# A change to a kernel

A Trainium2 kernel in Tile. Each change is traced through the code before it is run; then its result is given, and at the end why.

## The inputs

From the reference program:

~~~python
D_MODEL = 1024
BATCH = 1
SEQ = 256
DEPTH = 1
SSM_EXPAND = 2
SSM_D_INNER = SSM_EXPAND * D_MODEL
SSM_HEAD_DIM = 64
SSM_HEADS = SSM_D_INNER // SSM_HEAD_DIM
SSM_GROUPS = 4
SSM_HPG = SSM_HEADS // SSM_GROUPS
SSM_STATE = 128
SSM_CONV = 4
SSM_CHUNK = 128
SSM_CONV_DIM = SSM_D_INNER + 2 * SSM_GROUPS * SSM_STATE
NSA_HEADS = 16
NSA_HEAD_DIM = 64
NSA_WIDTH = NSA_HEADS * NSA_HEAD_DIM
NSA_KV_GROUPS = 2
NSA_HPG = NSA_HEADS // NSA_KV_GROUPS
NSA_KV_WIDTH = NSA_KV_GROUPS * NSA_HEAD_DIM
CMP_BLOCK = 32
CMP_STRIDE = 16
CMP_HIDDEN = 256
SEL_BLOCK = 64
SEL_TOPK = 4
WINDOW = 512
NSA_QBLOCK = 64
ROPE_THETA = 10000.0
MOE_GROUPS = 4
EXPERTS_PER_GROUP = 8
N_EXPERTS = MOE_GROUPS * EXPERTS_PER_GROUP
EXPERT_TOPK = 2
EXPERT_HIDDEN = 256
NORM_EPS = 1e-6
IN_SIZES = (SSM_D_INNER, SSM_CONV_DIM, SSM_HEADS, NSA_WIDTH, NSA_KV_WIDTH, NSA_KV_WIDTH, NSA_KV_WIDTH, NSA_KV_WIDTH, NSA_KV_WIDTH, NSA_KV_WIDTH, 3 * NSA_HEADS, D_MODEL, D_MODEL)
~~~

The reference program's inputs, by name, type and shape:

~~~text
x: float32 [1, 256, 1024]
c: float32 [1, 1024]
positions: int32 [1, 256]
w_ada: float32 [1, 1024, 6144]
b_ada: float32 [1, 6144]
norm1_g: float32 [1, 1024]
w_in: float32 [1, 1024, 9040]
conv_w: float32 [1, 4, 3072]
conv_b: float32 [1, 3072]
dt_bias: float32 [1, 32]
a_log: float32 [1, 32]
d_skip: float32 [1, 32]
ssm_norm_g: float32 [1, 2048]
w_ssm_out: float32 [1, 2048, 1024]
cmp_pe_k: float32 [1, 32, 64]
cmp_w1_k: float32 [1, 2048, 256]
cmp_w2_k: float32 [1, 256, 64]
cmp_pe_v: float32 [1, 32, 64]
cmp_w1_v: float32 [1, 2048, 256]
cmp_w2_v: float32 [1, 256, 64]
w_nsa_out: float32 [1, 1024, 1024]
w_o: float32 [1, 1024, 1024]
norm2_g: float32 [1, 1024]
w_router_group: float32 [1, 1024, 4]
b_router_group: float32 [1, 4]
w_router_expert: float32 [1, 1024, 32]
b_router_expert: float32 [1, 32]
w_exp_gate: float32 [1, 32, 1024, 256]
w_exp_up: float32 [1, 32, 1024, 256]
w_exp_down: float32 [1, 32, 256, 1024]
final_g: float32 [1024]
~~~

## The kernel

This version passes the check below. Parts that the changes do not touch are left out, as marked.

~~~python
from contextlib import ExitStack
from itertools import chain
import concourse.bass as bass
import concourse.tile as tile
from concourse import mybir
from concourse._compat import with_exitstack
F32 = mybir.dt.float32
F32R = mybir.dt.float32r
BF16 = mybir.dt.bfloat16
I32 = mybir.dt.int32
AF = mybir.ActivationFunctionType
OP = mybir.AluOpType
AX = mybir.AxisListType
PSUM = bass.MemoryType.PSUM
DRAM = bass.MemoryType.DRAM
D = 1024
# ... lines 17 to 21 left out
NE = 32
CAP = 32
NP0 = 12
NSLOT, NXTRA = 19, 4
WARM, WARMN = 1, 8
WN = 128
WARM0 = 6
WARM1 = 14
WARM2 = 1
# ... lines 31 to 48 left out
def R(ap):
    return ap.bitcast(F32R)
@with_exitstack
def tile_hybrid_block(ctx: ExitStack, tc: tile.TileContext, x, c, positions, w_ada, b_ada, norm1_g, w_in, conv_w,
                      conv_b, dt_bias, a_log, d_skip, ssm_norm_g, w_ssm_out, cmp_pe_k, cmp_w1_k, cmp_w2_k, cmp_pe_v,
                      cmp_w1_v, cmp_w2_v, w_nsa_out, w_o, norm2_g, w_router_group, b_router_group, w_router_expert,
                      b_router_expert, w_exp_gate, w_exp_up, w_exp_down, final_g, out, dbg=None):
    nc = tc.nc
    PE, V, A, G, SP = nc.tensor, nc.vector, nc.scalar, nc.gpsimd, nc.sync
# ... lines 58 to 60 left out
    psp = ctx.enter_context(tc.tile_pool(name="psp", bufs=1, space=PSUM))
# ... lines 62 to 64 left out
    csp = phase.enter_context(tc.tile_pool(name="csp", bufs=1))
    wk = phase.enter_context(tc.tile_pool(name="wk", bufs=1))
    def ps(b, name):
        return psp.tile([128, 512], F32, tag=f"b{b}", name=name)
    def work(shape, tag, name, bufs=1, dt=F32):
        return wk.tile(shape, dt, tag=tag, bufs=bufs, name=name)
    def const(shape, name, dt=F32):
        return csp.tile(shape, dt, name=name)
    def lasting(shape, name, dt=F32):
        return cst.tile(shape, dt, name=name)
    def stt(o, a, s, b, op0, op1):
        return V.scalar_tensor_tensor(o, a, s, b, op0=op0, op1=op1)
    def tt(o, a, b, op):
        return V.tensor_tensor(o, a, b, op=op)
    def ts(o, a, s1, op0, s2=None, op1=None):
        if op1 is None:
            return V.tensor_scalar(o, a, s1, None, op0=op0)
        return V.tensor_scalar(o, a, s1, s2, op0=op0, op1=op1)
    def warm(b, n):
        for _ in range(n):
            w = box["warm"]
            mm(b[:, 0:w.shape[1]], ident, w, True, True)
    def mm(o, l, r, start, stop):
        return PE.matmul(o, l, r, start=start, stop=stop)
    def dram(ap, off, dims):
        return bass.AP(tensor=ap.tensor, offset=ap.offset + off, ap=dims)
# ... lines 91 to 93 left out
    def mark(label):
        if "_marks" in dbg:
            dbg["_marks"].append((label, int(nc.get_next_instruction_name().split("-")[1])))
    free = [f"s{i}" for i in range(NSLOT)]
    tag_of, held, stream, box = {}, {}, [], {}
    st = {"keep": 0, "next": 0, "split": 0}
    def slot(name):
        tag = free.pop(0)
        tag_of[name] = tag
        return (big if tag[0] == "s" else box["xtra"]).tile([128, 2048], F32, tag=tag, name=name)
    def load_next():
        name, emit = stream[st["next"]]
        held[name] = slot(name)
# ... lines 107 to 114 left out
    def release(*names):
        for name in names:
            free.append(tag_of.pop(name))
            held.pop(name, None)
        pump()
# ... lines 120 to 124 left out
        def f(t):
            tv = t.rearrange("p (k n) -> p k n", k=8)
            for j in range(2):
                SP.dma_start(tv[:, :, j * 128:(j + 1) * 128],
                             dram(w_ada, j * 1024 + k * 128, [[6144, 128], [6144 * 128, 8], [1, 128]]))
        return f
    def ld(w, width, c0, n, k0=0, nk=8):
        def f(t):
            SP.dma_start(t[:, 0:nk * n].rearrange("p (k n) -> p k n", k=nk),
                         dram(w, c0 + k0 * 128 * width, [[width, 128], [width * 128, nk], [1, n]]))
        return f
    def ld_rows(w, e, pieces=1):
        def f(t):
            n = 2048 // pieces
            for j in range(pieces):
                SP.dma_start(t[:, j * n:(j + 1) * n], dram(w, e * D * 256 + j * n, [[2048, 128], [1, n]]))
# ... lines 141 to 144 left out
    for cb in range(4):
# ... lines 146 to 181 left out
    def split(src, shape, behind=None):
        h = wsp.tile([128, 1024], F32R, tag="wh", bufs=3, name="wh")[:, 0:shape[0] * shape[1]]
# ... lines 184 to 187 left out
            l = wsp.tile([128, 1024], F32R, tag="wl", bufs=2, name="wl")[:, 0:shape[0] * shape[1]]
        else:
            l = work([128, 1024], "wl3", "wl3", 1, F32R)[:, 0:shape[0] * shape[1]]
        hv, lv = (t.rearrange("p (a b) -> p a b", a=shape[0]) for t in (h, l))
# ... lines 192 to 201 left out
    X = slot("X")
    Xv = X.rearrange("p (t d) -> p t d", t=2)
# ... lines 204 to 211 left out
    ident = lasting([128, 128], "ident")
    G.affine_select(out=ident, in_=ones, pattern=[[1, 128]], compare_op=OP.is_equal, fill=0.0, base=0,
                    channel_multiplier=-1)
    box["warm"] = ident
    warm(ps(6, "warm"), WARM0)
# ... lines 217 to 219 left out
    G.affine_select(out=tri, in_=ones, pattern=[[1, 128]], compare_op=OP.is_ge, fill=0.0, base=0,
                    channel_multiplier=-1)
# ... lines 222 to 226 left out
    G.affine_select(out=maskn[:, 128:256], in_=maskn[:, 0:128], pattern=[[-1, 128]], compare_op=OP.is_ge, fill=BIG,
                    base=0, channel_multiplier=1)
    cval = const([128, 2, 16], "cval")
    G.memset(cval, 1.0)
    G.affine_select(out=cval, in_=cval, pattern=[[128, 2], [-16, 16]], compare_op=OP.is_ge, fill=0.0, base=-31,
                    channel_multiplier=1)
# ... lines 233 to 236 left out
    G.affine_select(out=rmask, in_=ones[:, 0:8], pattern=[[-16, 8]], compare_op=OP.is_ge, fill=0.0, base=0,
                    channel_multiplier=1)
    G.affine_select(out=rmask, in_=rmask, pattern=[[16, 8]], compare_op=OP.is_ge, fill=0.0, base=15,
                    channel_multiplier=-1)
# ... lines 241 to 246 left out
    iota64 = lasting([128, 64], "iota64")
    G.iota(iota64, pattern=[[1, 64]], base=-10000, channel_multiplier=0, allow_small_or_imprecise_dtypes=True)
    one16 = const([32, 1], "one16")
    G.affine_select(out=one16, in_=ones[0:32, 0:1], pattern=[[0, 1]], compare_op=OP.is_ge, fill=0.0, base=-16,
                    channel_multiplier=1)
    G.affine_select(out=one16, in_=one16, pattern=[[0, 1]], compare_op=OP.is_ge, fill=0.0, base=23,
                    channel_multiplier=-1)
    hpi = const([128, 1], "hpi")
    G.memset(hpi, HALF_PI)
    epsc = lasting([128, 1], "epsc")
    G.memset(epsc, EPS)
    b7 = ps(7, "cols1")
    PE.transpose(b7[:, 0:128], T1r, ident)
    box["warm"] = T1r
    warm(ps(6, "warm"), WARM1)
# ... lines 262 to 266 left out
    G.tensor_scalar(th, th, 0.5, 0.5, op0=OP.mult, op1=OP.add)
# ... lines 268 to 272 left out
        A.activation(o, ss, AF.Sqrt, bias=epsc, scale=1.0 / D)
# ... lines 274 to 436 left out
        A.activation(tn, q, AF.Tanh, scale=0.5)
        return q, tn
    def conv_silu(q, tn):
        G.tensor_tensor(tn, tn, q, op=OP.mult)
        G.tensor_tensor(q, tn, q, op=OP.add)
# ... lines 442 to 495 left out
    def weave(main, side, rate):
        acc = 0.0
        for _ in main:
# ... lines 499 to 531 left out
    for cb in range(4):
# ... lines 533 to 535 left out
    for _ in side:
# ... lines 537 to 539 left out
    QT = [slot("QTa"), slot("QTb")]
# ... lines 541 to 552 left out
    def side_rope():
# ... lines 554 to 567 left out
        A.activation(sink, ang, AF.Sin, scale=0.5)
        stt(ang, ang, -1.0, ang, OP.mult, OP.max)
        A.activation(cosk, ang, AF.Sin, bias=hpi, scale=-0.5)
# ... lines 571 to 576 left out
        def rope(o, a, lead, cos, sin, t):
            n = len(lead)
            cb, sb = (v[(slice(None),) + (None,) * n].to_broadcast([128, *lead, 32]) for v in (cos, sin))
# ... lines 580 to 658 left out
        A.activation(u_, u_, AF.Exp, scale=-1.0)
# ... lines 660 to 768 left out
        V.tensor_reduce(mc, PCf, axis=AX.X, op=OP.min)
        tt(PCf, PCf, mc[:, :, None].to_broadcast([128, 32, 16]), OP.subtract)
        A.activation(PCf, PCf, AF.Exp, scale=-1.0)
# ... lines 772 to 774 left out
        V.tensor_reduce(mc, PCf, axis=AX.X, op=OP.add)
# ... lines 776 to 787 left out
    def side_attn():
# ... lines 789 to 791 left out
        live = {}
        def scores(h):
            g = h // 8
            qv = R(QT[g]).rearrange("p (h t) -> p h t", h=8)[:, h % 8]
# ... lines 796 to 802 left out
            P = work([128, 768], "wA", f"P{h}", 4)
# ... lines 804 to 816 left out
        def weigh(h):
            P, sm, blk = live[h]
# ... lines 819 to 824 left out
        def turn(h):
            P = live[h][0]
            pa = ps(4, f"pa{h}")
            pb = ps(5, f"pb{h}")
            for s in range(2):
                PE.transpose(pa[:, s * 256:s * 256 + 128], P[:, s * 128:(s + 1) * 128], ident)
                PE.transpose(pa[:, s * 256 + 128:s * 256 + 256], P[:, 256 + s * 256:384 + s * 256], ident)
                PE.transpose(pb[:, s * 128:s * 128 + 128], P[:, 384 + s * 256:512 + s * 256], ident)
            A.activation(P[:, 0:512], pa, AF.Copy)
            V.tensor_copy(P[:, 512:768], pb[:, 0:256])
            live[h] = P
# ... lines 836 to 865 left out
    def ssd_norm(f):
# ... lines 867 to 869 left out
        A.activation(rh, rh, AF.Sqrt, bias=epsc[0:64], scale=1.0 / 512)
# ... lines 871 to 878 left out
        for j2 in range(2):
# ... lines 880 to 886 left out
            cs = slice(j2 * 1024, (j2 + 1) * 1024)
# ... lines 888 to 892 left out
    def side_ssd():
# ... lines 894 to 897 left out
        for g in range(4):
# ... lines 899 to 928 left out
            stt(cbm, b4[:, 0:256].rearrange("p (i t) -> p i t", i=2), 0.25,
                tri[:, None, :].to_broadcast([128, 2, 128]), OP.mult, OP.mult)
# ... lines 931 to 933 left out
            tt(we, acBv[:, 0, :, 127], acum[:, 0, g * 8:(g + 1) * 8], OP.subtract)
            A.activation(we, we, AF.Exp)
            A.activation(acB[:, 1024:2048], acB[:, 1024:2048], AF.Exp)
            for i in range(2):
                tt(XDv[:, i].rearrange("p (h d) -> p h d", h=8), bx[i].rearrange("p (h d) -> p h d", h=8),
                   hd[:, i, g * 8:(g + 1) * 8, None].to_broadcast([128, 8, 64]), OP.mult)
            yield
            XW = XD[:, 1024:1536]
            tt(XW.rearrange("p (h d) -> p h d", h=8), XDv[:, 0].rearrange("p (h d) -> p h d", h=8),
               we[:, :, None].to_broadcast([128, 8, 64]), OP.mult)
            b4 = ps(4, f"st{g}")
            mm(b4, bt, XW, True, True)
            tt(Ev[:, 0], Ev[:, 0], cbm[:, 0, None, :].to_broadcast([128, 8, 128]), OP.mult)
            ST = XD[:, 1536:2048]
            A.activation(ST, b4, AF.Copy)
            yield
            tt(Ev[:, 1], Ev[:, 1], cbm[:, 1, None, :].to_broadcast([128, 8, 128]), OP.mult)
            stt(acBv[:, 1], acBv[:, 1], 0.5, Bv[:, 4 + g, None, 128:256].to_broadcast([128, 8, 128]), OP.mult, OP.mult)
# ... lines 952 to 968 left out
            for jj in range(2):
                for j in range(2):
# ... lines 971 to 973 left out
                    stt(xs, xs, dcol[:, tl:tl + 1], by[jj][:, j * 256:(j + 1) * 256], OP.mult, OP.add)
                    stt(sz, xs, 0.5, sz, OP.mult, OP.mult)
# ... lines 976 to 983 left out
            A.activation(rs[32 * g:32 * g + 32], yb, AF.Copy)
            release(f"acB{g}", f"E{g}", f"XD{g}")
# ... lines 986 to 996 left out
    mark("xb")
# ... lines 998 to 1001 left out
    mark("z")
    SZ = box["SZ"] = [slot("SZa"), slot("SZb")]
    def z_evac(u, b):
        q = SZ[u // 4][:, (u % 4) * 512:(u % 4 + 1) * 512]
        A.activation(q, b, AF.Tanh, scale=0.5)
        stt(q, q, 1.0, b, OP.add, OP.mult)
    a2 = lasting([128, 32], "a2")
    sh2, sc2 = a2[:, 8:16], a2[:, 16:24]
    rw_ = lasting([128, 324], "rw")
    wrt, brt = rw_[:, 0:288].rearrange("p (k e) -> p k e", k=8), rw_[:, 288:324]
# ... lines 1012 to 1016 left out
    def router_weights():
        b = ps(7, "brow")
        for k in range(8):
            mm(b[:, 0:36], sh2[:, k:k + 1].to_broadcast([128, 128]), wrt[:, k], k == 0, k == 7)
        tt(brt, b[:, 0:36], brt, OP.add)
        tt(wrt, wrt, sc2[:, :, None].to_broadcast([128, 8, 36]), OP.mult)
    adR = drm.tile([4, 32, 128], F32, name="adR")
    adD = drm.tile([32, 128], F32, name="adD")
    def ada_use(n):
# ... lines 1026 to 1028 left out
        release(f"ad{j}{u}")
        rw = work([128, 256], "w1k", f"rwa{n}", 4)
        A.activation(rw, b[:, 0:256], AF.Copy)
        SP.dma_start(adR[:, 2 * n:2 * n + 2].rearrange("a r c -> a (r c)"), rw[0:128:32, :])
    def ada_out():
# ... lines 1034 to 1040 left out
        stt(aw[:, 0], aw[:, 0], one16, aw[:, 5], OP.add, OP.mult)
        A.dma_start(adD, aw[:, 0])
        b = ps(7, "adT")
        PE.transpose(b[:, 0:32], aw[:, 0], ident[0:32, 0:32])
# ... lines 1045 to 1048 left out
    for n, (nm, o) in enumerate(zga):
# ... lines 1050 to 1052 left out
        else:
            def ev(b, u=u, nm=nm[:2]):
                if u == 0:
                    box[nm] = slot(nm + "t")
# ... lines 1057 to 1060 left out
                A.activation(box[nm][:, u * 512:(u + 1) * 512], b, AF.Tanh, scale=0.5)
            items += fm_items(nm, ev)
            if nm == "ga3":
                items.append(((lambda: None), (lambda: release("HH", "HL")), None))
# ... lines 1065 to 1071 left out
    for u in range(4):
        def ev(b, u=u):
            q = slice(u * 512, (u + 1) * 512)
            TA = box["ga"]
            stt(TA[:, q], TA[:, q], 1.0, b, OP.add, OP.mult)
        items += fm_items(f"no{u}", ev, lambda: R(box["OH"]).rearrange("p (k t) -> p k t", k=8),
                          lambda: R(box["OL"]).rearrange("p (k t) -> p k t", k=8))
    items.append(((lambda: None), (lambda: release("OH", "OL")), None))
    hold = {}
    def yv(n, kh):
        return lambda: R(box[n][kh]).rearrange("p (k t) -> p k t", k=8)
    def so_items(u, kh):
        return fm_items(f"so{u}{kh}", lambda b: merge(u), yv("YH", kh), yv("YL", kh), bank=(7, 0, 1, 6)[u],
                        first=kh == 0, last=kh == 1, hold=hold.setdefault(u, {}))
    for u in range(3):
        items += so_items(u, 0)
    def bcast(o, r0, n):
        A.dma_start(o, bass.AP(tensor=adD.tensor, offset=adD.offset + r0 * 128, ap=[[0, 128], [1, n * 128]]))
    def turn_over():
        for _ in side:
            pass
        mark("so")
        phase.close()
        box["xtra"] = ctx.enter_context(tc.tile_pool(name="xtra", bufs=1))
        box["wk3"] = ctx.enter_context(tc.tile_pool(name="wk3", bufs=1))
        keep(1)
        free.extend(f"x{i}" for i in range(NXTRA))
        pump()
        G1 = box["G1"] = slot("G1")
        bcast(G1[:, 0:1024], 0, 8)
        one, tr, iotaG = G1[:, 1024:1152], G1[:, 1152:1280], G1[:, 1280:1296].rearrange("p (a b) -> p a b", a=2)
        ones2, triS = G1[:, 1296:1360].bitcast(BF16), G1[:, 1360:1424].bitcast(BF16)
        G.memset(one, 1.0)
        G.affine_select(out=tr, in_=one, pattern=[[1, 128]], compare_op=OP.is_gt, fill=0.0, base=0,
                        channel_multiplier=-1)
        G.tensor_copy(ones2, one)
        G.tensor_copy(triS, tr)
        G.iota(iotaG, pattern=[[0, 2], [1, 8]], base=-100, channel_multiplier=0,
               allow_small_or_imprecise_dtypes=True)
        low = G1[:, 1424:1488].rearrange("p (e j) -> p e j", e=8)
        G.affine_select(out=low, in_=one[:, 0:64].rearrange("p (e j) -> p e j", e=8), pattern=[[1, 8], [-1, 8]],
                        compare_op=OP.is_gt, fill=0.0, base=0, channel_multiplier=0)
        box.update(ones2=ones2, triS=triS, iotaG=iotaG, low=low)
    items.append(((lambda: None), turn_over, None))
    sq = lasting([128, 2, 2], "sq")
    def so_half():
        keep(3)
        release("YHa", "YLa")
        for n in ("MH", "ML", "GS"):
            box[n] = slot(n)
        keep(0)
        bcast(box["GS"], 8, 16)
    def merge(u):
        q, b, TG, TA, MH, ML = slice(u * 512, (u + 1) * 512), hold[u]["b"], *(box[n] for n in ("gs", "ga", "MH", "ML"))
        stt(TG[:, q], TG[:, q], 1.0, b, OP.add, OP.mult)
        tt(TA[:, q], TA[:, q], TG[:, q], OP.add)
        A.activation(R(MH)[:, q], TA[:, q], AF.Copy)
        tt(R(ML)[:, q], TA[:, q], MH[:, q], OP.subtract)
# ... lines 1130 to 1133 left out
    hb = {}
    def wo_items(kh, h):
        def piece(q):
            w = want(f"wo{kh}{h}").rearrange("p (k n) -> p k n", k=4)
            r = split(w[:, 2 * q:2 * q + 2], (2, 512))
            if q:
                release(f"wo{kh}{h}")
            return r
        def use(q, wh, wl):
            mhv, mlv = (R(box[n]).rearrange("p (k t) -> p k t", k=8) for n in ("MH", "ML"))
            for i in range(2):
                if kh == 0 and q == 0:
                    hb[i, h] = ps(2 + 2 * i + h, f"wo_p{i}{h}")
                t = slice(i * 128, i * 128 + 128)
                for kk in range(2):
                    k = kh * 4 + q * 2 + kk
                    mm(hb[i, h], mhv[:, k, t], wh[:, kk], k == 0, False)
                    mm(hb[i, h], mhv[:, k, t], wl[:, kk], False, False)
                    mm(hb[i, h], mlv[:, k, t], wh[:, kk], False, k == 7)
        return [((lambda q=q: piece(q)), (lambda a, b, q=q: use(q, a, b)), None) for q in range(2)]
    def wo_slots():
        keep(2)
        release("gst", "gat", "YHb", "YLb")
        box["HF"], box["HT"] = slot("HF"), slot("HT")
# ... lines 1158 to 1171 stand in the diff
            for j in range(4):
                PE.transpose(b[:, j * 128:(j + 1) * 128], Xv[:, i, h * 512 + j * 128:h * 512 + (j + 1) * 128], ident)
            o = HTv[:, 4 * h:4 * h + 4, i * 128:(i + 1) * 128]
            bv = b.rearrange("p (j t) -> p j t", j=4)
            if i:
                V.tensor_copy(o, bv)
            else:
                A.activation(o, bv, AF.Copy)
        for i in range(2):
            for k in range(4 * h, 4 * h + 4):
                mm(box["rout"][:, i * 36:(i + 1) * 36], HTv[:, k, i * 128:(i + 1) * 128], wrt[:, k],
                   i == 0 and k == 0, i == 1 and k == 7)
    for h in range(2):
        for kh in range(2):
            items += wo_items(kh, h)
            if h == kh == 0:
                items.insert(-1, ((lambda: None), wo_slots, None))
        items[-1] = (*items[-1][:2], (lambda h=h: residual(h)))
    weave(project(items), side, lambda: RATE_SSD if box.get("attn") else RATE_ATTN)
# ... lines 1191 to 1196 stand in the diff
    rt_at = [0]
    def rt(*shape):
        n = 1
        for k in shape:
            n *= k
        v = G1[:, rt_at[0]:rt_at[0] + n]
        rt_at[0] += n
        names = "abc"[:len(shape)]
        return v.rearrange(f"p ({' '.join(names)}) -> p {' '.join(names)}",
                           **dict(zip(names[1:], shape[1:]))) if len(shape) > 1 else v
    mark("router")
    v2 = const([128, 2], "v2")
    tt(v2, sq[:, :, 0], sq[:, :, 1], OP.add)
    r2 = const([128, 2], "r2")
# ... lines 1211 to 1217 stand in the diff
    box["warm"] = RL.rearrange("p i e -> p (i e)")
    warm(ps(4, "warmr"), WARM3)
    gl, le = RL[:, :, 0:4], RL[:, :, 4:36].rearrange("p i (g e) -> p i g e", g=4)
    gm, goh, giv = rt(2), rt(2, 4), rt(2)
    V.tensor_reduce(gm, gl, axis=AX.X, op=OP.max)
    for i in range(2):
        stt(goh[:, i], gl[:, i], gm[:, i:i + 1], iotaG[:, 0, 0:4], OP.is_equal, OP.mult)
    V.tensor_reduce(giv, goh, axis=AX.X, op=OP.min)
    tt(goh, iotaG[:, :, 0:4], giv[:, :, None].to_broadcast([128, 2, 4]), OP.is_equal)
    lsel = rt(2, 32).rearrange("p i (g e) -> p i g e", g=4)
    tt(lsel, le, goh[:, :, :, None].to_broadcast([128, 2, 4, 8]), OP.mult)
    leg = rt(2, 8)
    V.tensor_reduce(leg, lsel.rearrange("p i g e -> p i e g"), axis=AX.X, op=OP.add)
    more, same, rank = rt(2, 64), rt(2, 64), rt(2, 8)
    s8 = rt(2, 8)
    for i in range(2):
        vj, ve = leg[:, i, None, :].to_broadcast([128, 8, 8]), leg[:, i, :, None].to_broadcast([128, 8, 8])
        mi, si = (t[:, i].rearrange("p (e j) -> p e j", e=8) for t in (more, same))
        tt(si, vj, ve, OP.is_equal)
        tt(mi, vj, ve, OP.is_gt)
        tt(si, si, low, OP.mult)
        tt(mi, mi, si, OP.add)
        V.tensor_reduce(rank[:, i], mi, axis=AX.X, op=OP.add)
    ts(s8, rank, 1.5, OP.is_lt)
    sel = rt(32).bitcast(BF16)
    selv = sel.rearrange("p (i g e) -> p i g e", i=2, g=4)
    tt(selv, goh[:, :, :, None].to_broadcast([128, 2, 4, 8]), s8[:, :, None, :].to_broadcast([128, 2, 4, 8]), OP.mult)
    b = ps(7, "pos")
    mm(b[:, 0:64], triS, sel, True, False)
    mm(b[:, 32:64], ones2, sel[:, 0:32], False, False)
    mm(b[:, 64:96], ones2, sel[:, 0:32], False, False)
    mm(b[:, 64:96], ones2, sel[:, 32:64], False, True)
    vp = const([128, 2, 32], "vp")
    stt(vp, sel.rearrange("p (i e) -> p i e", i=2), -10000.0, b[:, 0:64].rearrange("p (i e) -> p i e", i=2), OP.mult, OP.add)
    mark("router2")
    keep(0)
    mark("experts")
    acc = {(i, h): ps(i * 2 + h, f"moe{i}{h}") for i in range(2) for h in range(2)}
    B4, B5, B6, B7 = (ps(n, f"moe{n}") for n in range(4, 8))
# ... lines 1257 to 1460 stand in the diff
    oh1, oh2, m1, m2, e2 = rt(2, 8), rt(2, 8), rt(2), rt(2), rt(2)
    ts(oh1, rank, 0.0, OP.is_equal)
    V.tensor_reduce(m1, leg, axis=AX.X, op=OP.max)
    stt(leg, oh1, -BIG, leg, OP.mult, OP.add)
    V.tensor_reduce(m2, leg, axis=AX.X, op=OP.max)
    ts(oh2, rank, 1.0, OP.is_equal)
    tt(e2, m2, m1, OP.subtract)
    A.activation(e2, e2, AF.Exp)
    V.tensor_reduce(gs_, ge, axis=AX.X, op=OP.add)
# ... lines 1470 to 1475 stand in the diff
    tt(oh2, oh2, w2_[:, :, None].to_broadcast([128, 2, 8]), OP.mult)
    tt(s8, oh1, oh2, OP.add)
    comb = const([128, 2, 32], "comb")
# ... lines 1479 to 1520 stand in the diff
    OUv, SJv = (t.rearrange("p (t d) -> p t d", t=2) for t in (OU, SJ))
    sf, vf, rf = carve(rw_[:, 256:264], (2, 2), (2,), (2,))
    for i in range(2):
        for h in range(2):
            cs = slice(h * 512, (h + 1) * 512)
            if h and not i:
                V.tensor_copy(SJv[:, i, cs], acc[i, h])
                V.tensor_tensor_reduce(out=OUv[:, i, cs], in0=SJv[:, i, cs], in1=SJv[:, i, cs], scale=1.0, scalar=0.0,
                                       op0=OP.mult, op1=OP.add, accum_out=sf[:, i, h:h + 1])
            else:
                A.activation(SJv[:, i, cs], acc[i, h], AF.Square, accum_out=sf[:, i, h:h + 1])
    tt(vf, sf[:, :, 0], sf[:, :, 1], OP.add)
    rsqrt(rf, vf, 2, "rf")
    for i in range(2):
        for h in range(2):
            cs = slice(h * 512, (h + 1) * 512)
            stt(OUv[:, i, cs], acc[i, h], rf[:, i:i + 1], FG[:, cs], OP.mult, OP.mult)
            (A if h else SP).dma_start(out[0, i * 128:i * 128 + 128, cs], OUv[:, i, cs])
_INS = ['x', 'c', 'positions', 'w_ada', 'b_ada', 'norm1_g', 'w_in', 'conv_w', 'conv_b', 'dt_bias', 'a_log', 'd_skip',
        'ssm_norm_g', 'w_ssm_out', 'cmp_pe_k', 'cmp_w1_k', 'cmp_w2_k', 'cmp_pe_v', 'cmp_w1_v', 'cmp_w2_v', 'w_nsa_out',
        'w_o', 'norm2_g', 'w_router_group', 'b_router_group', 'w_router_expert', 'b_router_expert', 'w_exp_gate',
        'w_exp_up', 'w_exp_down', 'final_g']
_OUTS = [((1, 256, 1024), 'float32')]
def kernel(**inputs):
# ... lines 1545 to 1551 left out
    for name in _INS:
        a = _np.ascontiguousarray(inputs[name])
        arrays[f"in_{name}_dram"] = a
        args.append(nc.dram_tensor(f"in_{name}_dram", a.shape, _mybir.dt.from_np(a.dtype), kind="ExternalInput").ap())
    for i, (shape, dtype) in enumerate(_OUTS):
        dt = _mybir.dt.from_np(_np.dtype(dtype))
        args.append(nc.dram_tensor(f"out_{i}_dram", shape, dt, kind="ExternalOutput").ap())
# ... lines 1559 to 1563 left out
~~~

## The check

Each version is built for the chip and then run in the instruction-level simulator with its race detector on. The run must end, and the outputs must be finite and agree with the reference within bounds. A version can fail by a data race, a semaphore race, a deadlock, NaN or inf, wrong values, a read of memory that it has not written, or a refusal by the build. The simulator fills memory that was never written with NaN and refuses most reads of bytes that still belong to an earlier tile. Tile gives a tile its slot at its first write; tiles of one tag take their slots in the order in which the code first writes them, while other ready work may be reordered; a deadlock over slots is found when the kernel is built. The race detector takes semaphore waits and drains, with what follows from them, as order. Queue order serves between TensorE's matmuls and transposes, except in the row-tile case below; on another engine it does not order a compute instruction's write after an earlier compute instruction's read, whatever the distance. It also counts as data races, when nothing orders them, two engines on one PSUM bank and 32-partition quadrant, reads included; two matmuls from different row tiles of one tiling mode into one bank and quadrant; and two Pool instructions in which different Q7 cores both read or both write the same 16 partitions, the cores being counted from each operand's start partition. A wait on an engine's compute instruction covers its earlier compute instructions. Most reads of SBUF or PSUM bytes last written under another tensor's name are refused, padding included.

## Change 1, to the kernel above

~~~diff
--- before.py
+++ after.py
@@ -1158,14 +1158,16 @@
         keep(0)
     def residual(h):
         cs = slice(h * 512, (h + 1) * 512)
-        HFv = box["HF"].rearrange("p (t d) -> p t d", t=2)
+        HFk = box["HF"].rearrange("p (t k q) -> p t k q", t=2, k=8)
         HTv = box["HT"].rearrange("p (k t) -> p k t", k=8)
         for i in range(2):
-            stt(HFv[:, i, cs], hb[i, h], 0.5, box["G1"][:, cs], OP.mult, OP.mult)
-            tt(Xv[:, i, cs], Xv[:, i, cs], HFv[:, i, cs], OP.add)
+            stt(hb[i, h], hb[i, h], 0.5, box["G1"][:, cs], OP.mult, OP.mult)
+            tt(Xv[:, i, cs], Xv[:, i, cs], hb[i, h], OP.add)
         for i in range(2):
             A.activation(hb[i, h], Xv[:, i, cs], AF.Square, accum_out=sq[:, i, h:h + 1])
-            G.tensor_tensor(HFv[:, i, cs], Xv[:, i, cs], box["GS"][:, 1024 + h * 512:1536 + h * 512], op=OP.mult)
+            G.tensor_tensor(HFk[:, i, :, h * 64:(h + 1) * 64].rearrange("p k q -> p q k"),
+                            Xv[:, i, cs].rearrange("p (q k) -> p q k", k=8),
+                            box["GS"][:, 1024 + h * 512:1536 + h * 512].rearrange("p (q k) -> p q k", k=8), op=OP.mult)
             if h == 0 and i == 0:
                 box["rout"] = ps(0, "rout")
             b = ps(6 + i, f"ht{h}{i}")
@@ -1191,6 +1193,7 @@
     dump("mh", box["MH"])
     dump("h", X)
     HFv = box["HF"].rearrange("p (t d) -> p t d", t=2)
+    HFk = box["HF"].rearrange("p (t k q) -> p t k q", t=2, k=8)
     release("MH", "ML")
     csp = box["wk3"]
     GS, G1, ones2, triS, iotaG, low = (box[n] for n in ("GS", "G1", "ones2", "triS", "iotaG", "low"))
@@ -1211,7 +1214,7 @@
     rsqrt(r2, v2, 2, "r2")
     for i in range(2):
         A.activation(HFv[:, i], HFv[:, i], AF.Identity, scale=r2[:, i:i + 1])
-        G.tensor_tensor(HFv[:, i], HFv[:, i], GS[:, 0:1024], op=OP.add)
+        G.tensor_tensor(HFk[:, i], HFk[:, i], GS[:, 0:1024].rearrange("p (q k) -> p k q", k=8), op=OP.add)
     RL = rt(2, 36)
     for i in range(2):
         stt(RL[:, i], box["rout"][:, i * 36:(i + 1) * 36], r2[:, i:i + 1], brt, OP.mult, OP.add)
@@ -1257,204 +1260,76 @@
     for i in range(2):
         for h in range(2):
             mm(acc[i, h], ident, Xv[:, i, h * 512:(h + 1) * 512], True, False)
-    release("X")
     def carve(t, *shapes):
         at, r = 0, []
         for sh in shapes:
             n = 1
             for k in sh:
                 n *= k
-            v, names = t[:, at:at + n], "abcd"[:len(sh)]
+            v, names = t[:, at:at + n], "abcde"[:len(sh)]
             at += n
             r.append(v.rearrange(f"p ({' '.join(names)}) -> p {' '.join(names)}",
                                  **dict(zip(names[1:], sh[1:]))) if len(sh) > 1 else v)
         return r
     def wtile(tag, name):
         return wsp.tile([128, 1024], F32, tag=tag, bufs={"wh": 3, "wl": 2}[tag], name=name)
-    (XG,) = carve(wtile("wh", "XG"), (1024,))
-    g2, DD = carve(wtile("wh", "DD"), (512,), (2, 2, 2, 64))
-    xo, ddo, ho = carve(wtile("wh", "xo"), (512,), (2, 2, 64), (256,))
-    (Y,) = carve(wtile("wl", "Y"), (2, 512))
-    DT0, DT1, DTo = carve(wtile("wl", "DT"), (256,), (256,), (256,))
-    (hp,) = carve(rw_, (256,))
-    hTp = csp.tile([128, 2, 64], F32, name="hT")
-    hTo = xo[:, 0:128].rearrange("p (m s) -> p m s", m=2)
-    def gather(o, dd, banks, name):
-        mark("x_gather" + name)
-        n = o.shape[1] // 8
-        per = 512 // n
-        for c in range(8 // per):
-            b = banks[c]
-            for j in range(per):
-                for i in range(2):
-                    q = b[:, j * n:(j + 1) * n]
-                    if len(dd[i].shape) == 3:
-                        q = q.rearrange("p (a s) -> p a s", a=dd[i].shape[1])
-                    k = c * per + j
-                    mm(q, HFv[:, i, k:D:8], dd[i], j == 0 and i == 0, j == per - 1 and i == 1)
-            if c:
-                V.tensor_copy(o[:, c * 512:(c + 1) * 512], b)
-            else:
-                A.activation(o[:, c * 512:(c + 1) * 512], b, AF.Copy)
-    box["warm"] = box["HF"][:, 0:WN]
-    class Rows:
-        def __init__(self, tag, parts, dd, xg, tiles, bup, bdn):
-            self.tag, self.parts, self.dd, self.xg, self.bup, self.bdn = tag, parts, dd, xg, bup, bdn
-            self.last = tag == "p15"
-            self.DT, self.ws, self.h, self.hT, self.Y = tiles
-        def where(self, b):
-            mark("x_where" + self.tag)
-            for i in range(2):
-                PE.transpose(b[:, i * 128:(i + 1) * 128], self.dd[i], ident)
-            n0, n = self.parts[0][0], len(self.parts)
-            for i in range(2):
-                mm(b[:, 256:256 + n], self.dd[i], comb[:, i, n0:n0 + n], i == 0, i == 1)
-            A.activation(R(self.DT), b[:, 0:256], AF.Copy)
-            for n, (e, r0, nr) in enumerate(self.parts):
-                ts(self.ws[64 + r0:64 + r0 + nr], b[64 + r0:64 + r0 + nr, 256 + n:257 + n], 0.5, OP.mult)
-        def up(self, parts=None):
-            mark("x_up" + self.tag)
-            h, parts = self.h, parts or self.parts
-            bg = bu = self.bup
-            if self.last and parts[0][0] == NE - 1:
-                bg, bu = B5, B7
-            ku = [(k, u) for k in range(8) for u in range(2)]
-            if self.last:
-                ku.sort(key=lambda t: t[1])
-            for n, (k, u) in enumerate(ku):
-                if bu is B7 and self.last and n >= WARMN and n % 2 == 0:
-                    warm(B6, WARM)
-                for e, r0, nr in parts:
-                    mm((bg, bu)[u][64 * u + r0:64 * u + r0 + nr, 0:256], self.xg(k)[:, r0:r0 + nr],
-                       held[f"{'gu'[u]}{e}"][:, k * 256:(k + 1) * 256], k == 0, k == 7)
-            r0, nr = parts[0][1], sum(p[2] for p in parts)
-            gr, ur = slice(r0, r0 + nr), slice(64 + r0, 64 + r0 + nr)
-            A.activation(h[gr], bg[gr, 0:256], AF.Tanh, scale=0.5)
-            stt(h[ur], h[gr], 1.0, bg[gr, 0:256], OP.add, OP.mult)
-            if self.last:
-                ts(h[ur], h[ur], self.ws[ur], OP.mult)
-                tt(h[ur], h[ur], bu[ur, 0:256], OP.mult)
-            else:
-                stt(h[ur], h[ur], self.ws[ur], bu[ur, 0:256], OP.mult, OP.mult)
-        def down(self):
-            mark("x_down" + self.tag)
-            b, hT = self.bdn, self.hT
-            if self.last:
-                warm(B6, WARM2)
-            for m in range(2):
-                PE.transpose(b[:, m * 64:(m + 1) * 64], self.h[64:128, m:256:2], ident[64:128, 64:128])
-            V.tensor_copy(hT.rearrange("p m s -> p (m s)"), b[:, 0:128])
-            if self.last:
-                warm(B6, WARM2)
-            for m in range(2):
-                for (e, r0, nr) in self.parts:
-                    for hh in range(2):
-                        mm(b[64 * hh + r0:64 * hh + r0 + nr, :], hT[:, m, r0:r0 + nr],
-                           held[f"d{e}"][:, m * 1024 + hh * 512:m * 1024 + hh * 512 + 512], m == 0, m == 1)
-        def result(self):
-            b, Y = self.bdn, self.Y
-            tt(b, b, g2, OP.mult)
-            A.activation(R(Y[:, 0]), b, AF.Copy)
-            tt(R(Y[:, 1]), b, Y[:, 0], OP.subtract)
-        def scatter(self):
-            mark("x_scatter" + self.tag)
-            for i in range(2):
-                for hh in range(2):
-                    q = slice(64 * hh, 64 * hh + 64)
-                    for l in range(2):
-                        mm(acc[i, hh], R(self.DT[q, i * 128:(i + 1) * 128]), R(self.Y[q, l]), False,
-                           self.last and l == 1)
+    free.insert(0, tag_of.pop("X"))
+    XG = slot("XG")[:, 0:2048]
+    XGv = XG.rearrange("p (k a s r) -> p k a s r", k=8, a=2, s=2)
+    (DD,) = carve(wtile("wh", "DD"), (2, 2, 2, 2, 64))
+    DTs = carve(wtile("wh", "DT"), (2, 256), (2, 256))
+    g2, hp = carve(wtile("wh", "g2"), (512,), (2, 256))
+    Ys = [carve(wtile("wl", f"Y{n}"), (2, 512))[0] for n in range(2)]
+    (hT,) = carve(rw_, (2, 2, 64))
+    wss = [const([128, 2], f"ws{i}") for i in range(2)]
+    PEng, DENG = mybir.EngineType.PE, mybir.EngineType.DVE
     for hh in range(2):
         A.dma_start(g2[64 * hh:64 * hh + 64], bass.AP(tensor=adD.tensor, offset=adD.offset + (24 + 4 * hh) * 128,
                                                       ap=[[0, 64], [1, 512]]))
-    DTs, wss = (DT0, DT1), [const([128, 1], f"ws{i}") for i in range(2)]
-    pairs = {}
-    def quad(q):
-        XGv = XG.rearrange("p (k n) -> p k n", k=8)
-        def hot(a):
-            for i in range(2):
+    ctx.enter_context(tc.manual_schedule())
+    vpp = vp.rearrange("p i (a b) -> p i a b", b=2)
+    vE = const([128, 2, 16], "vE")
+    def onehots(q):
+        for i in range(2):
+            for a in range(2):
                 e0 = 4 * q + 2 * a
-                tt(DD[:, i, a].rearrange("p u (e s) -> p u e s", e=2),
+                tt(DD[:, i, a, 0].rearrange("p u (e r) -> p u e r", e=2),
                    vp[:, i, None, e0:e0 + 2, None].to_broadcast([128, 2, 2, 32]),
                    iota64[:, None, None, 0:32].to_broadcast([128, 2, 2, 32]), OP.is_equal)
-        def rows_of(a, xg):
-            e0, p = 4 * q + 2 * a, 2 * q + a
-            pairs[p] = Rows(f"p{p}", [(e0, 0, 32), (e0 + 1, 32, 32)],
-                            [DD[:, i, a].rearrange("p u s -> p (u s)") for i in range(2)], xg,
-                            (DTs[p % 2], wss[p % 2], hp, hTp, Y), B4, B5)
-        for a in range(2):
-            hot(a)
-            rows_of(a, lambda k, a=a: XGv[:, k, a * 64:(a + 1) * 64])
-        gather(XG, [DD[:, i, :, 0] for i in range(2)], (B6, B5 if q else B7), f"q{q}")
-    def pair(p, ov=(), before=None):
-        def also():
-            for _ in ov:
-                break
-        if before:
-            before()
-        also()
-        if p == 15:
-            pairs[15].up(pairs[15].parts[0:1])
-            also()
-            if not before:
-                pairs[14].scatter()
-            pairs[15].up(pairs[15].parts[1:2])
-            for _ in ov:
-                pass
-            yield
-        pairs[p].up()
-        also()
-        also()
-        yield
-        if p and not before:
-            pairs[p - 1].scatter()
-        also()
-        pairs[p].down()
-        also()
-        pairs[p].result()
-        yield
-    vb = const([128, 2], "vb")
-    ot = DTo, const([128, 1], "wso"), ho, hTo, Y
-    xov = xo.rearrange("p (k n) -> p k n", k=8)
-    def overflow(e, level):
-        ts(vb, vp[:, :, e], float(CAP + 64 * level), OP.subtract)
-        for i in range(2):
-            tt(ddo[:, i], vb[:, i:i + 1, None].to_broadcast([128, 2, 64]), iota64[:, None, :].to_broadcast([128, 2, 64]),
-               OP.is_equal)
-        yield
-        gather(xo, [ddo[:, i, 0] for i in range(2)], (B6,), f"o{e}_{level}")
-        r = Rows(f"o{e}_{level}", [(e, 0, 64)], [ddo[:, i].rearrange("p u s -> p (u s)") for i in range(2)],
-                 lambda k: xov[:, k], ot, B7, B7)
-        r.where(B7)
-        yield
-        r.up()
-        yield
-        r.down()
-        r.result()
-        yield
-        r.scatter()
-        yield
-    def levels(e, rc, level):
-        with tc.If(rc > CAP + 64 * level):
-            for _ in overflow(e, level):
-                pass
-            if level < 3:
-                levels(e, rc, level + 1)
-    def general(p):
-        for e in (2 * p, 2 * p + 1):
-            rc = nc.values_load(cnt[0:1, e:e + 1], engines=ENGINES, min_val=0, max_val=256)
-            levels(e, rc, 0)
-    ENGINES = (mybir.EngineType.PE, mybir.EngineType.DVE, mybir.EngineType.Activation)
-    quad(0)
-    cnt = const([128, 32], "cnt", I32)
+            tt(DD[:, i, :, 1], vE[:, i, 2 * q:2 * q + 2, None, None].to_broadcast([128, 2, 2, 64]),
+               iota64[:, None, None, :].to_broadcast([128, 2, 2, 64]), OP.is_equal)
+    q_ = rt(32)
+    qv = q_.rearrange("p (a b) -> p a b", b=2)
+    ch = rt(16)
+    dv = rt(2, 16)
+    cnt = rt(32)
     V.tensor_copy(cnt, b[:, 64:96])
-    over = rt(2, 32)
-    ts(over[:, 0], b[:, 64:96], float(CAP), OP.is_gt)
-    ts(over[:, 1], b[:, 64:96], float(CAP + 64), OP.is_gt, 4.0, OP.mult)
-    tt(over[:, 0], over[:, 0], over[:, 1], OP.add)
-    ov2 = over[:, 0].rearrange("p (a b) -> p a b", b=2)
-    code, now = const([128, 16], "code", I32), const([1, 1], "now")
-    stt(code, ov2[:, :, 1], 2.0, ov2[:, :, 0], OP.mult, OP.add)
+    ts(q_, cnt, float(CAP), OP.is_gt)
+    stt(ch, qv[:, :, 0], 0.0, qv[:, :, 1], OP.is_equal, OP.mult)
+    tt(dv, vpp[:, :, :, 1], vpp[:, :, :, 0], OP.subtract)
+    tt(dv, dv, ch[:, None, :].to_broadcast([128, 2, 16]), OP.mult)
+    stt(vE, vpp[:, :, :, 0], -float(CAP), dv, OP.add, OP.add)
+    onehots(0)
+    def gather(bank, DDq, c, n):
+        per = 512 // n
+        for j in range(per):
+            k = c * per + j
+            for i in range(2):
+                o = bank[:, j * n:(j + 1) * n]
+                if len(DDq[i].shape) == 3:
+                    o = o.rearrange("p (a r) -> p a r", r=DDq[i].shape[2])
+                mm(o, HFk[:, i, k], DDq[i], j == 0 and i == 0, j == per - 1 and i == 1)
+    def xg_copy(c, bank):
+        if c % 2:
+            V.tensor_copy(XG[:, c * 512:(c + 1) * 512], bank)
+        else:
+            A.activation(XG[:, c * 512:(c + 1) * 512], bank, AF.Copy)
+    named = [DD[:, i, :, :, 0].rearrange("p a s r -> p (a s) r") for i in range(2)]
+    for c, bank in enumerate((B4, B5, B6, B7)):
+        gather(bank, named, c, 256)
+        xg_copy(c, bank)
+    code = const([128, 16], "code", I32)
+    stt(code, ch, 2.0, qv[:, :, 0], OP.mult, OP.add)
     ge, gs_ = rt(2, 4), rt(2)
     tt(ge, gl, gm[:, :, None].to_broadcast([128, 2, 4]), OP.subtract)
     A.activation(ge, ge, AF.Exp)
@@ -1470,6 +1345,7 @@
     w1_ = rt(2)
     w2_ = rt(2)
     stt(w1_, e2, 1.0, gs_, OP.add, OP.mult)
+    ts(w1_, w1_, 2.0, OP.mult)
     V.reciprocal(w1_, w1_)
     tt(w2_, w1_, e2, OP.mult)
     tt(oh1, oh1, w1_[:, :, None].to_broadcast([128, 2, 8]), OP.mult)
@@ -1479,42 +1355,212 @@
     combv = comb.rearrange("p i (g e) -> p i g e", g=4)
     tt(combv, goh[:, :, :, None].to_broadcast([128, 2, 4, 8]), s8[:, :, None, :].to_broadcast([128, 2, 4, 8]), OP.mult)
     dump("comb", comb.rearrange("p i e -> p (i e)"))
+    combp = comb.rearrange("p i (a b) -> p i a b", b=2)
+    cE = const([128, 2, 16], "cE")
+    tt(dv, combp[:, :, :, 1], ch[:, None, :].to_broadcast([128, 2, 16]), OP.mult)
+    ts(ch, ch, 0.0, OP.is_equal)
+    tt(cE, combp[:, :, :, 0], ch[:, None, :].to_broadcast([128, 2, 16]), OP.mult)
+    tt(cE, cE, dv, OP.add)
+    class Pair:
+        def __init__(self, p):
+            self.p, self.q, self.a = p, p // 2, p % 2
+            self.es = (2 * p, 2 * p + 1)
+            self.DT, self.ws, self.last = DTs[p % 2], wss[p % 2], p == 15
+        def dd(self, i, s):
+            return DD[:, i, self.a, s].rearrange("p u r -> p (u r)")
+        def where(self):
+            mark(f"x_where{self.p}")
+            for s in range(2):
+                for i in range(2):
+                    PE.transpose(B5[:, (s * 2 + i) * 128:(s * 2 + i + 1) * 128],
+                                 self.dd(i, s), ident)
+            A.activation(R(self.DT.rearrange("p s t -> p (s t)")), B5, AF.Copy)
+        def weights(self, b, at):
+            for i in range(2):
+                mm(b[:, at:at + 2], self.dd(i, 0),
+                   comb[:, i, 2 * self.p:2 * self.p + 2], i == 0, False)
+            for i in range(2):
+                mm(b[:, at + 2:at + 3], self.dd(i, 1),
+                   cE[:, i, self.p:self.p + 1], False, i == 1)
+            for j in range(2):
+                r = slice(64 + 32 * j, 96 + 32 * j)
+                V.tensor_copy(self.ws[r, 0:1], b[r, at + j:at + j + 1])
+            V.tensor_copy(self.ws[64:128, 1:2], b[64:128, at + 2:at + 3])
+        def up(self, js=(0, 1)):
+            mark(f"x_up{self.p}")
+            for k in range(8):
+                for u in range(2):
+                    for j in js:
+                        r0 = 64 * u + 32 * j
+                        mm(B4[r0:r0 + 32, 0:256], XGv[:, k, self.a, 0, 32 * j:32 * j + 32],
+                           held[f"{'gu'[u]}{self.es[j]}"][:, k * 256:(k + 1) * 256], k == 0, k == 7)
+        def either(self, f):
+            rv = nc.values_load(code[0:1, self.p:self.p + 1], engines=(PEng,), min_val=0, max_val=2)
+            with tc.If(rv > 0):
+                with tc.If(rv < 2) as c:
+                    f(self.es[0])
+                with c.Else():
+                    f(self.es[1])
+        def up_others(self):
+            def f(e):
+                for k in range(8):
+                    for u in range(2):
+                        mm(B4[64 * u:64 * u + 64, 256:512], XGv[:, k, self.a, 1],
+                           held[f"{'gu'[u]}{e}"][:, k * 256:(k + 1) * 256], k == 0, k == 7)
+            self.either(f)
+        def act(self):
+            f = hp.rearrange("p s n -> p (s n)")
+            A.activation(f[0:64], B4[0:64], AF.Tanh, scale=0.5)
+            stt(f[64:128], f[0:64], 1.0, B4[0:64], OP.add, OP.mult)
+            for s in range(2):
+                stt(hp[64:128, s], hp[64:128, s], self.ws[64:128, s:s + 1], B4[64:128, s * 256:(s + 1) * 256], OP.mult,
+                    OP.mult)
+        def turn(self):
+            for s in range(2):
+                for m in range(2):
+                    PE.transpose(B4[:, (s * 2 + m) * 64:(s * 2 + m + 1) * 64], hp[64:128, s, m:256:2],
+                                 ident[64:128, 64:128])
+        def turned(self):
+            V.tensor_copy(hT.rearrange("p s m r -> p (s m r)"), B4[:, 0:256])
+        def down(self, js=(0, 1)):
+            mark(f"x_down{self.p}")
+            for m in range(2):
+                for j in js:
+                    for hh in range(2):
+                        mm(B6[64 * hh + 32 * j:64 * hh + 32 * j + 32, :], hT[:, 0, m, 32 * j:32 * j + 32],
+                           held[f"d{self.es[j]}"][:, m * 1024 + hh * 512:m * 1024 + hh * 512 + 512], m == 0, m == 1)
+        def down_others(self):
+            def f(e):
+                for m in range(2):
+                    for hh in range(2):
+                        mm(B7[64 * hh:64 * hh + 64, :], hT[:, 1, m],
+                           held[f"d{e}"][:, m * 1024 + hh * 512:m * 1024 + hh * 512 + 512], m == 0, m == 1)
+            self.either(f)
+        def result(self):
+            for s, bank in enumerate((B6, B7)):
+                tt(bank, bank, g2, OP.mult)
+                A.activation(R(Ys[s][:, 0]), bank, AF.Copy)
+            for s, bank in enumerate((B6, B7)):
+                tt(R(Ys[s][:, 1]), bank, Ys[s][:, 0], OP.subtract)
+        def scatter(self):
+            mark(f"x_scatter{self.p}")
+            for s in range(2):
+                for i in range(2):
+                    for l in range(2):
+                        for hh in range(2):
+                            q = slice(64 * hh, 64 * hh + 64)
+                            mm(acc[i, hh], R(self.DT[q, s, i * 128:(i + 1) * 128]), R(Ys[s][q, l]), False,
+                               self.last and s == 1 and l == 1)
+    vG = const([128, 2, 32], "vG")
+    more_ = const([128, 32], "more", I32)
+    any_ = const([128, 1], "any", I32)
+    def left():
+        cov, lv, t = rt(32), rt(32), rt(32)
+        covv = cov.rearrange("p (a b) -> p a b", b=2)
+        V.memset(cov, float(CAP + 64))
+        ts(covv[:, :, 1], qv[:, :, 0], -64.0, OP.mult, float(CAP + 64), OP.add)
+        tt(vG, vp, cov[:, None, :].to_broadcast([128, 2, 32]), OP.subtract)
+        tt(cov, cnt, cov, OP.subtract)
+        ts(lv, cov, 0.0, OP.is_gt)
+        for n in (64.0, 128.0, 192.0):
+            stt(lv, cov, n, lv, OP.is_gt, OP.add)
+        V.tensor_copy(more_, lv)
+        V.tensor_reduce(t[:, 0:1], lv, axis=AX.X, op=OP.max)
+        V.tensor_copy(any_, t[:, 0:1])
+    def general():
+        FG_, FU, FD, FX = (slot(f"F{n}") for n in "gudx")
+        cb, vb, wsF = const([128, 2], "cb"), const([128, 2], "vb"), const([128, 1], "wsF")
+        xf, df = FX[:, 0:512], FX[:, 512:768].rearrange("p (i u r) -> p i u r", i=2, u=2)
+        yf, DTf = Ys[0], DTs[0][:, 0]
+        ra = nc.values_load(any_[0:1, 0:1], min_val=0, max_val=4)
+        with tc.If(ra > 0):
+            with tc.For_i(0, NE) as e:
+                rn = nc.values_load(more_[0:1, bass.ds(e, 1)], min_val=0, max_val=4)
+                with tc.If(rn > 0):
+                    V.tensor_copy(cb, comb[:, :, bass.ds(e, 1)].rearrange("p i o -> p (i o)"))
+                    V.tensor_copy(vb, vG[:, :, bass.ds(e, 1)].rearrange("p i o -> p (i o)"))
+                    for t, w in ((FG_, w_exp_gate), (FU, w_exp_up), (FD, w_exp_down)):
+                        A.dma_start(t, w[0, bass.ds(e, 1)].rearrange("e (p k) n -> (e p) (k n)",
+                                                                     p=128))
+                    with tc.For_i(0, rn) as _:
+                        for i in range(2):
+                            ts(df[:, i], iota64[:, None, :].to_broadcast([128, 2, 64]), vb[:, i:i + 1], OP.is_equal)
+                        gather(B6, [df[:, i, 0] for i in range(2)], 0, 64)
+                        V.tensor_copy(xf, B6)
+                        for i in range(2):
+                            PE.transpose(B5[:, i * 128:(i + 1) * 128], df[:, i].rearrange("p u r -> p (u r)"), ident)
+                        A.activation(R(DTf), B5[:, 0:256], AF.Copy)
+                        for i in range(2):
+                            mm(B7[:, 0:1], df[:, i].rearrange("p u r -> p (u r)"), cb[:, i:i + 1], i == 0, i == 1)
+                        V.tensor_copy(wsF[64:128], B7[64:128, 0:1])
+                        for k in range(8):
+                            for u, t in enumerate((FG_, FU)):
+                                mm(B4[64 * u:64 * u + 64, 0:256], xf[:, k * 64:(k + 1) * 64],
+                                   t[:, k * 256:(k + 1) * 256], k == 0, k == 7)
+                        A.activation(hp[0:64, 0], B4[0:64, 0:256], AF.Tanh, scale=0.5)
+                        stt(hp[64:128, 0], hp[0:64, 0], 1.0, B4[0:64, 0:256], OP.add, OP.mult)
+                        stt(hp[64:128, 0], hp[64:128, 0], wsF[64:128], B4[64:128, 0:256], OP.mult, OP.mult)
+                        for m in range(2):
+                            PE.transpose(B5[:, m * 64:(m + 1) * 64], hp[64:128, 0, m:256:2], ident[64:128, 64:128])
+                        V.tensor_copy(hT[:, 0].rearrange("p m r -> p (m r)"), B5[:, 0:128])
+                        for m in range(2):
+                            for hh in range(2):
+                                mm(B6[64 * hh:64 * hh + 64, :], hT[:, 0, m],
+                                   FD[:, m * 1024 + hh * 512:m * 1024 + hh * 512 + 512], m == 0, m == 1)
+                        tt(B6, B6, g2, OP.mult)
+                        A.activation(R(yf[:, 0]), B6, AF.Copy)
+                        tt(R(yf[:, 1]), B6, yf[:, 0], OP.subtract)
+                        for i in range(2):
+                            for l in range(2):
+                                for hh in range(2):
+                                    r = slice(64 * hh, 64 * hh + 64)
+                                    mm(acc[i, hh], R(DTf[r, i * 128:(i + 1) * 128]), R(yf[r, l]), False, False)
+                        ts(vb, vb, 64.0, OP.subtract)
+        release("Fg", "Fu", "Fd", "Fx")
+    pairs = [Pair(p) for p in range(16)]
+    pairs[0].where()
+    pairs[0].weights(B4, 256)
+    left()
     release("HT", "GS", "G1")
-    V.tensor_copy(now.bitcast(I32), code[0:1, 0:1])
-    pairs[0].where(B5)
     for p in range(16):
-        def whole(p=p):
-            if p:
-                pairs[p - 1].scatter()
-            general(p)
-        ways = [pair(p), pair(p, overflow(2 * p, 0)), pair(p, overflow(2 * p + 1, 0)), pair(p, before=whole)]
-        rv = nc.values_load(now.bitcast(I32), engines=ENGINES, min_val=0, max_val=15)
-        for part in range(2 if p < 15 else 1):
-            with tc.If(rv < 1) as c0:
-                next(ways[0])
-            with c0.Else():
-                with tc.If(rv < 2) as c1:
-                    next(ways[1])
-                with c1.Else():
-                    with tc.If(rv < 3) as c2:
-                        next(ways[2])
-                    with c2.Else():
-                        next(ways[3])
-            if p < 15:
-                mark(f"x_release{p}")
-                release(*(f"{n}{e}" for e in (2 * p, 2 * p + 1) for n in ("d" if part else "gu")))
-            if p < 15 and not part:
-                G.tensor_copy(now, hp[64:65, 0:1])
-                G.tensor_copy(now.bitcast(I32), code[0:1, p + 1:p + 2])
-            if p % 2 and p < 15 and not part:
-                quad(p // 2 + 1)
+        P, prev = pairs[p], pairs[p - 1] if p else None
+        nxt = pairs[p + 1] if p < 15 else None
+        if p == 15:
+            general()
+        P.up()
+        P.up_others()
         if p < 15:
-            pairs[p + 1].where(B7 if p % 2 else B6)
+            release(*(f"{n}{e}" for e in P.es for n in "gu"))
+        P.act()
+        if prev and p < 15:
+            prev.scatter()
+        if nxt:
+            nxt.where()
+        more = P.a and nxt
+        if more:
+            for c, bank in enumerate((B6, B7)):
+                gather(bank, named, c, 256)
+                xg_copy(c, bank)
+        P.turn()
+        P.turned()
+        if nxt:
+            nxt.weights(B4, 256)
+        if not P.a and P.q < 7:
+            onehots(P.q + 1)
+        if more:
+            for c, bank in enumerate((B6, B7), 2):
+                gather(bank, named, c, 256)
+                xg_copy(c, bank)
+        P.down()
+        P.down_others()
+        if p < 15:
+            release(*(f"d{e}" for e in P.es))
+        P.result()
+        if p == 14:
+            P.scatter()
     FG = slot("FG")
     A.dma_start(FG[:, 0:1024], dram(final_g, 0, [[0, 128], [1, 1024]]))
-    A.activation(vb[0:1, 0:1], hp[32:33, 0:1], AF.Sqrt, scale=0.0, bias=epsc[0:1])
-    pairs[15].down()
-    pairs[15].result()
+    A.activation(wss[0][0:1, 0:1], hp[32:33, 0, 0:1], AF.Sqrt, scale=0.0, bias=epsc[0:1])
     pairs[15].scatter()
     mark("last")
     OU, SJ = slot("OU"), slot("SJ")
~~~

### Trace

1. Hunks in order.
- `residual`: the gated term goes in place into PSUM `hb`; HF is now written only by Pool, through the `HFk` (t k q) layout.
- After the weave: an `HFk` view is added. The norm add on Pool uses `HFk` and a permuted `GS`.
- Experts: X's tag goes to `XG`; `DD`, `DTs`, `g2`, `hp`, `Ys` are carved from three `wh` and two `wl` tiles; `hT` lies in `rw_`; `manual_schedule` is entered; quad gathers use B4 to B7.
- Weights: `w1_` is doubled before the reciprocal; `cE` is new; class `Pair`; `left`; `general`; a new loop over 16 pairs; PE-only Ifs.

2. HF layout. `HFk[:, i, :, h*64:(h+1)*64]` is [128, 8, 64], turned to q,k; `Xv[:, i, cs]` as (q k) with k=8 is [128, 64, 8]. Channel 8q+k lands at k*128+q, and h=1 gives q 64 to 127, so both halves fill all 1024 columns per i. The later add views `GS[:, 0:1024]` as k,q with q=128, the same channel map. `ld_rows` puts channels 8p..8p+7 on partition p, so `HFk[:, i, k]` as stationary meets weight columns `k*256`. The layouts agree.

3. In-place `stt(hb[i, h], hb[i, h], 0.5, ...)`: one PSUM input, an SBUF input and an fp32 output. The Trainium skill allows VectorE one PSUM tensor input and 4-byte writes, so this is legal. Square overwrites `hb` only after the X update read it, a dependency that Tile tracks.

4. Does XG overwrite a live X? `free.insert(0, tag_of.pop("X"))` followed by `slot("XG")` pops that same tag. X's last printed readers are the `mm(acc[i, h], ident, Xv...)` just above. XG's first write therefore waits for that release, with no cycle: every X access stands earlier in the code.

5. Sizes. DD is 2·2·2·2·64 = 1024; DT is 512+512; g2 with hp is 512+512; each Y is 1024; hT is 256 of `rw_`'s 324, and the tail's `rw_[:, 256:264]` is apart. `wrt` was last read by rout. In G1, `rt` runs: 484 after `sel`, 596 after `cnt`, 648 after `w2_`, 744 after `left`; below 1024, where `one` begins. New consts: about 744 bytes against 728 removed, so growth is about 16 bytes before padding.

6. G1 is released before the loop. Does the loop read an `rt` view? `code`, `vE`, `cE`, `vG`, `more_`, `any_`, `comb` and `vp` are all consts; `qv` and `cnt` are last used by `left()`, which precedes the release. No stale view remains.

7. `cnt` reads `b` (tile "pos") on bank 7 before `gather` first writes B7. The old order had that read after; now the accessors of "pos" all precede, which suits ordered emission too.

8. Gather: n=256, per=2, `start` only at j=0, i=0. The Trainium skill says first_mm clears the whole bank's bits for the quadrants written, so j=1 overwrites and then adds. Columns come out as (a s) r, as `XGv` reads them.

9. Overflow arithmetic. Even 40, odd 10: q=(1,0), ch=0, code=1, vE=v_even−32. Even 10, odd 40: ch=1, code=2, vE=v_odd−32. Both 40: ch=0, code=1, and odd's `cov` is 32, so `left` counts 8>0, one general round. Neither: vE matches no iota entry, so DD's s=1 part and its weight are zero.

10. If the branch is skipped, does `act` read unwritten B4[:, 256:512]? The first gather wrote all of B4 (c=0) and `weights` only columns 256 to 258. Values are finite, and ws column 1 is 0, so hp s=1 is 0. B7 likewise: c=3 of the gather wrote it fully, `result` multiplies it by g2 a few times until the next odd pair refills it, and the s=1 scatter multiplies by a zero DT. No NaN arises.

11. `weights`: first_mm at i=0 for columns 256,257; column 258 starts with clear bits, then adds. It runs after `turned` copied B4[:, 0:256], or for p=0 before `up`. `up` has four groups on quadrants 0, 32, 64, 96; `up_others` clears bits of finished groups only, never data.

12. Trips. p=0: up, act, where(1) to DTs[1], turn, weights(1), onehots(1) after pair 1's one-hots were used, down, result. p=1: scatter(0) reads DTs[0] before where(2) writes it; XG is rewritten after pair 1's up. p=7 repeats p=1 with quad 4. p=14: scatters itself at the end; onehots is skipped because q=7. p=15: general, up, act, no where, down, result, then its scatter. `Ys` is rewritten only after the previous scatter.

13. Row tiles: `scatter` uses rows 0 for acc[i,0] and 64 for acc[i,1], different banks. `turn` always uses rows 64 into B4. In the changed code no pair of row tiles of one tiling mode meets in one bank. DVE and ACT accesses to B6 and B7 in `result` are within one tile each, which Tile serializes by bank.

14. PE-only Ifs: the bodies hold matmuls only, and `values_load` names PE only, so no other engine needs the branch. The weights read there were read by `up` or `down` as well.

15. `general`: at p=15 the live slots are XG, HF and six weights of 23, so four F slots exist. DTs[0], Ys[0], hp, hT are idle after pair 14's scatter, and the last pair's DT and ws have index 1. DRAM views merge: 2048·128 = 262144 per expert. FX reads only the 768 columns written. Loops nest For in If in For with a register bound; whether `manual_schedule` and `For_i` accept this is not shown, and nothing printed contradicts it.

16. Dummy Sqrt writes wss[0], which pair 15 does not use. The doubled `w1_` replaces the old 0.5 factor for both experts.

17. Weighing: no fault was established. The riskiest access is `act` reading B4[:, 256:512] after a skipped branch; the full gather into B4 with zero ws closes it. The remaining risk is a build refusal or hang in the dynamic loops. The forecast is a pass.

Verdict before the run: it passes the check (chance of passing: 69 in 100).

### Result

The version passed the check. It also gave the right result on a Trainium2 chip.

## Why change 1 passed

A near version deadlocked:

~~~text
DeadlockException: Deadlock detected!
Tile g7_5404 (needed by I-5405, InstDMACopy from kernel.py::140) is waiting for a slot of tag 'x3' of pool 'xtra' (bufs=1); all of that tag's slots are held by G1_4722.
Tile moe7_5299 (needed by I-5343, InstMatmult from kernel.py::88) is waiting for a slot of tag 'b7' of pool 'psp' (bufs=1); all of that tag's slots are held by pos_5285.
If the tiles on a line above must be live at the same time, raise bufs= for their tag or give some of them another tag.
  line 1603, in kernel: with _tile.TileContext(nc) as tc:
~~~

From that version to this one:

~~~diff
--- before.py
+++ after.py
@@ -1288,5 +1288,4 @@
                                                       ap=[[0, 64], [1, 512]]))
     ctx.enter_context(tc.manual_schedule())
-    cnt = b[:, 64:96]
     vpp = vp.rearrange("p i (a b) -> p i a b", b=2)
     vE = const([128, 2, 16], "vE")
@@ -1304,4 +1303,6 @@
     ch = rt(16)
     dv = rt(2, 16)
+    cnt = rt(32)
+    V.tensor_copy(cnt, b[:, 64:96])
     ts(q_, cnt, float(CAP), OP.is_gt)
     stt(ch, qv[:, :, 0], 0.0, qv[:, :, 1], OP.is_equal, OP.mult)
@@ -1438,7 +1439,8 @@
         def result(self):
             for s, bank in enumerate((B6, B7)):
-                tt(Ys[s][:, 1], bank, g2, OP.mult)
-                A.activation(R(Ys[s][:, 0]), Ys[s][:, 1], AF.Copy)
-                (V if self.last else G).tensor_tensor(R(Ys[s][:, 1]), Ys[s][:, 1], Ys[s][:, 0], op=OP.subtract)
+                tt(bank, bank, g2, OP.mult)
+                A.activation(R(Ys[s][:, 0]), bank, AF.Copy)
+            for s, bank in enumerate((B6, B7)):
+                tt(R(Ys[s][:, 1]), bank, Ys[s][:, 0], OP.subtract)
         def scatter(self):
             mark(f"x_scatter{self.p}")
~~~

Under `manual_schedule` nothing printed lets a later VectorE read be drawn ahead of VectorE's `xg_copy` of B7, which needs the blocked matmul, so in this kernel the VectorE reads of the bank-7 tile "pos" must come before that `xg_copy`. The new version does this with `cnt = rt(32)` and `V.tensor_copy(cnt, b[:, 64:96])`, both ahead of `for c, bank in enumerate((B4, B5, B6, B7))`. After the copy `cnt` is SBUF in G1, and "pos" has no later reader.

The near version had `cnt = b[:, 64:96]`, a PSUM view. `left()` still reads it in `tt(cov, cnt, cov, OP.subtract)`, after the gather. Tile `moe7_5299` then needs tag 'b7' for matmul I-5343 while `pos_5285` holds it, and the read that would free "pos" stands on VectorE behind the `xg_copy` of B7, which needs that matmul. That is the message's second line. Its first line, `g7_5404` waiting for 'x3' held by `G1_4722`, is likely a consequence: G1's `rt` views are used in `left()` too.

The slot rule comes from the message and the check; that `manual_schedule` keeps code order is inferred. The passing kernel also read `b[:, 64:96]` after `quad(0)` wrote B7, but had no `manual_schedule`, so the ready copy could move ahead. The change in `result` does not bear on this deadlock.

The trace in hindsight. The forecast was right. Step 7 decided it: it saw that the old read of bank 7 came after the gather and that "the accessors of "pos" all precede, which suits ordered emission too". The near version's deadlock is what that order avoids. Recounted, `rt` runs 484, 596, 648, 744, and the consts are 744 against 728 bytes.

Step 17 put the riskiest access at `act` reading B4 and left a hang only to the dynamic loops; the near run's hang came from the slot of step 7 instead. Step 15 rested on unseen builder behaviour: whether `manual_schedule` and `For_i` with a register bound are accepted. The build now settles acceptance; whether the check's inputs enter `general`'s rounds is not shown.

To carry over. When code moves under a manual schedule, list each PSUM view kept by name and confirm its last read stands before the first write of the next tile of that tag; if a later function still reads it, see whether it was copied to SBUF first.
